# A change to a kernel

A Trainium2 kernel in Tile. Each change is traced through the code before it is run; then its result is given, and at the end why.

## The inputs

From the reference program:

~~~python
D_MODEL = 1024
BATCH = 1
SEQ = 1024
DEPTH = 2
HEAD_DIM = 64
NSA_HEADS = 8
NSA_GROUPS = 2
NSA_HPG = NSA_HEADS // NSA_GROUPS
CMP_BLOCK = 32
CMP_STRIDE = 16
CMP_HIDDEN = 256
SEL_BLOCK = 64
N_SEL = 8
WINDOW = 512
FORCE_BONUS = 1e4
DSA_HEADS = 8
IDX_HEADS = 4
IDX_DIM = 64
DSA_TOPK_MAX = 256
Q_BLOCK = 128
N_BUCKETS = 32
T5_MAX_DIST = 128
N_ATTN_HEADS = NSA_HEADS + DSA_HEADS
LRU_WIDTH = 512
LRU_BLOCKS = 8
LRU_BLOCK_DIM = LRU_WIDTH // LRU_BLOCKS
CONV_WIDTH = 4
LRU_C = 8.0
MLSTM_HEADS = 4
MLSTM_DIM = 128
MLSTM_WIDTH = MLSTM_HEADS * MLSTM_DIM
MLSTM_CHUNK = 64
PLE_DIM = 256
RMS_EPS = 1e-6
NEG = -1e30
N_EVEN = (DEPTH + 1) // 2
N_ODD = DEPTH // 2
NSA_WIDTH = NSA_HEADS * HEAD_DIM
DSA_WIDTH = DSA_HEADS * HEAD_DIM
NSA_KV = NSA_GROUPS * HEAD_DIM
ATTN_SPLITS = (NSA_WIDTH, 6 * NSA_KV, 3 * NSA_HEADS, NSA_WIDTH,
               DSA_WIDTH, HEAD_DIM, HEAD_DIM, IDX_HEADS * IDX_DIM, IDX_DIM, IDX_HEADS, DSA_WIDTH)
ATTN_IN = sum(ATTN_SPLITS)
~~~

The reference program's inputs, by name, type and shape:

~~~text
x: float32 [1, 1024, 1024]
p: float32 [2, 1, 1024, 256]
norm_g: float32 [2, 1024]
final_g: float32 [1024]
ple_w: float32 [2, 256, 1024]
ple_gate_w: float32 [2, 1024, 1024]
t5_table: float32 [32, 16]
attn_w_in: float32 [1, 1024, 3292]
attn_w_out: float32 [1, 1024, 1024]
cmp_pos_k: float32 [1, 32, 64]
cmp_w1_k: float32 [1, 2048, 256]
cmp_w2_k: float32 [1, 256, 64]
cmp_pos_v: float32 [1, 32, 64]
cmp_w1_v: float32 [1, 2048, 256]
cmp_w2_v: float32 [1, 256, 64]
rec_w_in: float32 [1, 1024, 3592]
rec_w_out: float32 [1, 1024, 1024]
lru_conv_w: float32 [1, 4, 512]
lru_conv_b: float32 [1, 512]
lru_wa: float32 [1, 8, 64, 64]
lru_ba: float32 [1, 512]
lru_wx: float32 [1, 8, 64, 64]
lru_bx: float32 [1, 512]
lru_lambda: float32 [1, 512]
mlstm_conv_w: float32 [1, 4, 1024]
mlstm_conv_b: float32 [1, 1024]
mlstm_b_i: float32 [1, 4]
mlstm_b_f: float32 [1, 4]
~~~

## The kernel

This version passes the check below. Parts that the changes do not touch are left out, as marked.

~~~python
import math
from contextlib import ExitStack
import numpy as np
import concourse.bass as bass
import concourse.tile as tile
from concourse import mybir
from concourse._compat import with_exitstack
F32 = mybir.dt.float32
F32R = mybir.dt.float32r
BF = mybir.dt.bfloat16
I32 = mybir.dt.int32
AF = mybir.ActivationFunctionType
OP = mybir.AluOpType
AX = mybir.AxisListType
S = 1024
D = 1024
KT = 8
NT = 8
BIG = 1e30
INF = 3e38
AHEAD, MID = 6, 2
STEPS = (2, 3)
WARM = 14
LOAD, PREP = 1, 5
LB = 5
GAP = 6
FILL = (0, 0, 0, 1)
PT = 6
LATER = (((40, 30), (80, 30)), ((40, 30), (40, 30), (0, 0)))
HOLD = {1: 4, 2: 5}
PRI = 0
TINY = 1.1754943508222875e-38
EPS = 1e-6
C_ID, C_W, C_CM, C_FORCE, C_ANY, C_TRI, C_LAST, C_MLC, C_END = 0, 128, 512, 640, 768, 769, 897, 1025, 1153
def rd(ap):
    return ap.bitcast(F32)
class Pinned:
    def __init__(self, tc, eng):
        self.tc, self.eng = tc, eng
    def __getattr__(self, name):
        def call(*args, **kw):
            return self.tc.keep_in_program_order(getattr(self.eng, name)(*args, **kw))
        return call
@with_exitstack
def trunk_kernel(ctx: ExitStack, tc: tile.TileContext, a, out):
    nc = tc.nc
    T, V, A, G = nc.tensor, nc.vector, nc.scalar, nc.gpsimd
    const = ctx.enter_context(tc.tile_pool(name="const", bufs=1))
    wq = nc.gpsimd
    h1 = ctx.enter_context(tc.tile_pool(name="h1", bufs=8))
    dram = ctx.enter_context(tc.tile_pool(name="dram", bufs=1, space=bass.MemoryType.DRAM))
    def wide(pool, shape, dt=F32, name="wide"):
        return pool.tile(list(shape), dt, name=name, tag="wide")
    def tmp(dt=F32, name="tmp", shape=(128, 512)):
        return tmpp.tile(list(shape), dt, name=name, tag="tmp")
    def mm2(name="mm2"):
        return psum.tile([128, 1024], F32, name=name, tag="mm", bufs=2)
    def mm1(name="mm1"):
        return psum.tile([128, 512], F32, name=name, tag="m1", bufs=3)
    def mmn(name):
        return psum.tile([128, 512], F32, name=name, tag="n1", bufs=1)
    scopes = {}
    def enter(name, **kw):
        scopes[name] = ExitStack()
        return scopes[name].enter_context(tc.tile_pool(name=name, reuse_waits="tile", **kw))
    def leave(*names):
        for n in names:
            scopes.pop(n).close()
# ... lines 69 to 72 left out
    bigp = enter("big", bufs=7)
    wts, stage = enter("wts", bufs=3), 3
    small = enter("small", bufs=1)
    tmpp = enter("tmp0", bufs=5)
    def big(dt=F32, name="big", shape=(128, 1024)):
        return bigp.tile(list(shape), dt, name=name, tag="big")
    def key(dt=F32R, name="key"):
        return l0.tile([128, 1024], dt, name=name, tag="key", bufs=5)
    cst = const.tile([128, 128], F32, name="cst")
    cst0 = l0.tile([128, C_TRI - C_W], F32, name="cst0")
    ident = cst[:, C_ID:C_ID + 128]
    gn = const.tile([128, 3, KT], F32, name="gn")
    ones = const.tile([128, 1], F32, name="ones")
    V.memset(ones, 1.0)
    zero = const.tile([128, 1], F32, name="zero")
    V.memset(zero, 0.0)
    junkc = const.tile([128, 1], F32, name="junkc")
    lo, hi = slice(0, 64), slice(64, 128)
    def split(h, l, src, eng=V):
        A.activation(h, src, AF.Copy)
        eng.tensor_tensor(l, src, rd(h), op=OP.subtract)
    HALF = (slice(0, 512), slice(512, 1024))
    def square_sum(x, acc):
        sq = tmp(name="sq")[:, :x.shape[1]]
        A.activation(sq, x, AF.Square)
        if acc is None:
            return sq
        V.tensor_tensor(sq, acc, sq, OP.add)
        return sq
    def rstd(parts, table):
        ps = mmn("ps_ss")
        n = parts[0].shape[1] // 128
        for t in range(n):
            for j, acc in enumerate(parts):
                T.matmul(ps[:, t:t + 1], acc[:, t * 128:(t + 1) * 128], ones, start=j == 0, stop=j == len(parts) - 1)
        v = small.tile([128, 3, n], F32, name="rs", bufs=2)
        V.tensor_scalar(v[:, 0], ps[:, :n], 1.0 / D, EPS, op0=OP.mult, op1=OP.add)
# ... lines 110 to 116 left out
        for _ in range(1 if table else 3):
# ... lines 118 to 122 left out
    def along(v):
        r = mmn("ps_rs")
        for t in range(v.shape[1]):
            T.matmul(r[:, t * 128:(t + 1) * 128], v[:, t:t + 1].to_broadcast([128, 128]), ident, start=True, stop=True)
        return r
    def halves(pool, name):
        w = [wide(pool, (128, 2, 2, 512), F32R, name) for _ in range(KT // 2)]
        return [(w[k // 2][:, k % 2, 0], w[k // 2][:, k % 2, 1]) for k in range(KT)]
    def scaled(x, g, k, h, l):
        A.activation(h, x, AF.Copy, scale=gn[:, g, k:k + 1])
        V.scalar_tensor_tensor(l, x, gn[:, g, k:k + 1], rd(h), op0=OP.mult, op1=OP.subtract)
    def norms(acc, cols, rows, i, table=False, later=0):
        c = rstd(acc, table)
        V.tensor_copy(cols[:, i * 4:i * 4 + 4], c)
        with tc.high_priority(offset=-later):
            A.activation(rows[:, HALF[i]], along(c), AF.Copy)
    def weights(src, shape, dst=None, space=None):
        a, b = shape
        wh, wl = dst or (wts.tile([128, 1024], F32R, name="wh", tag="wh"),
                         wts.tile([128, 1024], F32R, name="wl", tag="wl"))
        step = max(1, 512 // b)
        for i in range(0, a, step):
            m = min(step, a - i) * b
            w = space or wts.tile([128, 512], F32, name="w", tag="w", bufs=stage)
            wq.dma_start(w[:, :m].rearrange("p (a b) -> p a b", b=b), src[:, i:min(a, i + step)])
            split(wh[:, i * b:i * b + m], wl[:, i * b:i * b + m], w[:, :m], G)
        return [(wh[:, i * b:i * b + b], wl[:, i * b:i * b + b]) for i in range(a)]
    def mm3(ps, wh, wl, xh, xl, first, last):
        T.matmul(ps, wh, xh, start=first, stop=False)
        T.matmul(ps, wh, xl, start=False, stop=False)
        T.matmul(ps, wl, xh, start=False, stop=last)
    def proj(src, X, nk=KT, w=None):
        w = w or weights(src, (nk, 128))
        ps = mm2("ps_proj")
        for c, sl in enumerate(HALF):
            for k in range(nk):
                mm3(ps[:, sl], *w[k], *X[c][k], k == 0, k == nk - 1)
        return ps
    def tokens(X, t, k):
        sl = slice(t % 4 * 128, t % 4 * 128 + 128)
        h, l = X[t // 4][k]
        return h[:, sl], l[:, sl]
    def pair(dt=F32R, n=("kh", "kl")):
        return big(dt, n[0]), big(dt, n[1])
    def times_norm(ps, scale=1.0):
        for sl in HALF:
            t = tmp(name="pn")
            V.scalar_tensor_tensor(t, ps[:, sl], scale, nrow[:, sl], op0=OP.mult, op1=OP.mult)
            yield sl, t
    def stack_q(ps, dst):
        for sl, t in times_norm(ps):
            for e in range(2):
                own, oth = slice(e * 64, e * 64 + 64), slice(64 - e * 64, 128 - e * 64)
                A.activation(dst[e][own, sl], t[own], AF.Copy)
                V.tensor_tensor(dst[e][oth, sl], t[own], rd(dst[e][own, sl]), OP.subtract)
    def stack_k(t, own, kh, kl):
        oth = slice(64 - own.start, 128 - own.start)
        A.activation(kh[own], t[own], AF.Copy)
        A.activation(kh[oth], t[own], AF.Copy)
        V.tensor_tensor(kl[own], t[own], rd(kh[own]), OP.subtract)
        V.tensor_tensor(kl[oth], t[own], rd(kh[own]), OP.subtract)
    def stack_hl(t, own, k):
        oth = slice(64 - own.start, 128 - own.start)
        A.activation(k[own], t[own], AF.Copy)
        V.tensor_tensor(k[oth], t[own], rd(k[own]), OP.subtract)
    nc.gpsimd.dma_start(gn, a["gn"])
    nc.gpsimd.dma_start(cst, a["cst"][:, :C_W])
    nc.gpsimd.dma_start(cst0, a["cst"][:, C_W:C_TRI])
    wbx = xp.tile([128, 4224], F32R, name="wbx", tag="x")
    wb = []
    ncol = const.tile([128, NT], F32, name="ncol")
    nrow = const.tile([128, S], F32, name="nrow")
    A.activation(ncol[:, :1], zero, AF.Sqrt)
    X = [halves(h1, "x0") for _ in range(2)]
    xin, win = [], []
    def load_x(i, k):
        x = key(F32, "x") if len(xin) < 5 else big(name="x")
        xin.append(x.rearrange("p (a b) -> p a b", a=2))
        nc.sync.dma_start(xin[-1], a["x"][k:k + 2, :, HALF[i]].rearrange("k p s -> p k s"))
    def load_wb(w, n):
        w = w[:, :n * 348].rearrange("p (a b) -> p a b", a=n)
        nc.sync.dma_start(w, a["wb"][:, len(win):len(win) + n, :])
        win.extend(w[:, j] for j in range(n))
    load_x(0, 0)
    for j in range(2):
        load_wb(wts.tile([128, 512], F32, name="w", tag="w", bufs=stage), 1)
    load_x(0, 2)
    load_wb(small.tile([128, 1024], F32, name="wb", tag="bt"), 2)
    load_x(0, 4)
    load_wb(big(name="wb"), 2)
    load_x(0, 6)
    load_wb(big(name="wb"), 2)
    for k in range(0, KT, 2):
        load_x(1, k)
    idle = rel.tile([128, 512], BF, name="idle", tag="relu")
    V.memset(idle, 0.0)
    ps = mmn("ps_idle")
    for _ in range(WARM):
        T.matmul(ps, idle[:, :128], idle, start=True, stop=True)
    PV, PA = Pinned(tc, V), Pinned(tc, A)
    part = lambda i, k: xin[4 * i + k // 2][:, k % 2]
    def scale_tile(i, k):
        h, l = X[i][k]
        PA.activation(h, part(i, k), AF.Copy, scale=gn[:, 0, k:k + 1])
        PV.scalar_tensor_tensor(l, part(i, k), gn[:, 0, k:k + 1], rd(h), op0=OP.mult, op1=OP.subtract)
    def square(i, k, acc):
        sq = tmp(name="sq")
        PA.activation(sq, part(i, k), AF.Square)
        if acc is not None:
            PV.tensor_tensor(sq, acc, sq, OP.add)
        return sq
    for k in range(KT):
        b = wbx[:, k * 696:k * 696 + 696] if k < 6 else big(F32R, "wb")
        wb.append((b[:, :348], b[:, 348:696]))
        PA.activation(wb[k][0], win[k], AF.Copy)
        G.tensor_tensor(wb[k][1], win[k], rd(wb[k][0]), op=OP.subtract)
        scale_tile(0, k)
    acc = None
    for k in range(KT):
        acc = square(0, k, acc)
        scale_tile(1, k)
    norms([acc], ncol, nrow, 0, True)
    acc = None
    for k in range(KT):
        acc = square(1, k, acc)
    norms([acc], ncol, nrow, 1, True)
    tok = l0.tile([128, NT, 348], F32, name="tok")
    gate, wi = tok[:, :, 320:344], tok[:, :, 344:]
    banks = [m[:, sl] for m in (mm2("ps_tok"), mm2("ps_tok")) for sl in HALF] + [mm1("ps_tok") for _ in range(3)]
    for t in range(NT):
        ps = banks[t] if t < 7 else mm2("ps_tok")
        for k in range(KT):
            mm3(ps[:, :348], *tokens(X, t, k), *wb[k], k == 0, k == KT - 1)
        A.activation(tok[:, t], ps[:, :348], AF.Copy, scale=ncol[:, t:t + 1])
    A.activation(gate, gate, AF.Sigmoid)
    A.activation(junkc, gate[:, NT - 1, :1], AF.Exp)
    V.tensor_scalar(wi, wi, 0.0625, None, op0=OP.mult)
    sm = small.tile([128, 288], F32, name="sm")
    nc.sync.dma_start(sm, a["sm"])
    pos, w2 = sm[:, :32].rearrange("p (a b) -> p a b", a=2), sm[:, 32:288].rearrange("p (a b c) -> p a b c", a=2, b=2)
    t5 = tmp(name="t5", shape=(96, 32))
    nc.sync.dma_start(t5, a["t5"])
    tb = small.tile([96, 16], F32, name="tb")
    tbb = small.tile([97, 16], BF, name="tbb")
    tbp = small.tile([96, 16], BF, name="tbp")
    ohb = small.tile([97, 2, 383], BF, name="ohb", tag="bt")
    nc.gpsimd.dma_start(ohb, a["oh"])
    V.memset(tbb[96:97], BIG)
    V.tensor_tensor(tb, t5[:, 16:], t5[:, :16], OP.subtract)
    for c in range(3):
        V.tensor_copy(tbp, tb)
        V.tensor_copy(tbb[c * 32:c * 32 + 32], tbp[c * 32:c * 32 + 32])
        V.tensor_tensor(tb, tb, tbp, OP.subtract)
    bd = dram.tile([16, 128, 385], F32, name="bd")
    bd1 = dram.tile([16, 384], F32, name="bd1")
    ps = mm1("ps_b")
    T.matmul(ps[:16, :383], tbb, ohb[:, 1], start=True, stop=True)
    brow = tmp(name="brow", shape=(16, 384))
    A.activation(brow[:, :383], ps[:16, :383], AF.Copy)
    nc.sync.dma_start(bd1[:, :383], brow[:, :383])
    for g in range(0, 16, 4):
        nc.scalar.dma_start(bd[g:g + 4, :, :383].rearrange("h p c -> p h c"),
                          bd1[g:g + 4, :383].unsqueeze(0).to_broadcast([128, 4, 383]))
    biasc = l0.tile([128, 8, 120], F32, name="biasc")
    G.memset(biasc[:, :, :48], 0.0)
    G.memset(biasc[:, :, 63:], BIG)
    ps = mm1("ps_bc")
    for i in range(15):
        c = i - 8
        T.matmul(ps[:, i * 16:(i + 1) * 16], ohb[:, 0, 96 - 16 * c:224 - 16 * c], tbb, start=True, stop=True)
    A.activation(biasc[:, :, 48:63], ps[:, :240].rearrange("p (j h) -> p h j", h=16)[:, :8], AF.Copy)
    qi = []
    for c in range(2):
        q2 = pair(n=("qi", "qi"))
        stack_q(proj(a["wa"][c], X), q2)
        qi += q2
    ps = proj(a["wa"][2], X)
    ki, kb = pair(), key()
    for sl, t in times_norm(ps):
        stack_k(t, lo, ki[0][:, sl], ki[1][:, sl])
        stack_hl(t, hi, kb[:, sl])
    def fetched(c):
        wh, wl = (wts.tile([128, 1024], F32R, name=n, tag=n) for n in ("wh", "wl"))
        parts = []
        for i in range(2):
            sl = slice(i * 512, i * 512 + 512)
            w = wts.tile([128, 512], F32, name="w", tag="w", bufs=stage)
            wq.dma_start(w.rearrange("p (a b) -> p a b", b=128), a["wa"][c][:, i * 4:i * 4 + 4])
            def part(w=w, sl=sl):
                PA.activation(wh[:, sl], w, AF.Copy)
                G.tensor_tensor(wl[:, sl], w, rd(wh[:, sl]), op=OP.subtract)
            parts.append(part)
        return [(wh[:, k * 128:k * 128 + 128], wl[:, k * 128:k * 128 + 128]) for k in range(KT)], parts
    chunks = list(range(7, 23)) + [3, 4, 6, 5]
    got = [fetched(chunks[0]), fetched(chunks[1])]
    ready = [f for _, parts in got for f in parts]
    xall = xp.tile([128, 4224], F32, name="xall", tag="x")
    mall = l0.tile([128, 4224], BF, name="mall")
    xs, ms = {}, {}
    POOL = ()
    for t in range(2, NT):
        n = 128 * (t + 1)
        xs[t] = xall[:, 64 * t * (t + 1) - 384:64 * t * (t + 1) - 384 + n]
        ms[t] = mall[:, 64 * t * (t + 1) - 384:64 * t * (t + 1) - 384 + n]
        for h in range(4):
            for c in range(0, n, 512):
                m = min(512, n - c)
                ps = mm1("ps_idx")
                for i in range(2):
                    T.matmul(ps[:, :m], qi[h][:, t * 128:(t + 1) * 128], ki[i][:, c:c + m], start=i == 0, stop=i == 1)
                x = xs[t][:, c:c + m]
                e = V
                r = rel.tile([128, 512], F32, name="relu", tag="relu")
                PA.activation(r[:, :m], ps[:, :m], AF.Relu)
                if h == 0:
                    e.tensor_scalar(x, r[:, :m], wi[:, t, 0:1], None, op0=OP.mult)
                else:
                    e.scalar_tensor_tensor(x, r[:, :m], wi[:, t, h:h + 1], x, op0=OP.mult, op1=OP.add)
        if ready:
            ready.pop(0)()
        V.tensor_tensor(xs[t][:, n - 128:], xs[t][:, n - 128:], cst0[:, C_CM - C_W:C_CM - C_W + 128], OP.add)
    qd = dram.tile([4, NT, 64, 2, 4, 128], F32, name="qd")
    zd = dram.tile([8, 128, S], F32, name="zd")
    ks, kw = [key(), key()], [key(), key()]
    def keys_of_groups(t, dst, sl):
        stack_hl(t, lo, dst[0][:, sl])
        stack_hl(t, hi, dst[1][:, sl])
    ACT_T = (2, 5, 7)
    thr = const.tile([128, 6], F32, name="thr")
    for t in range(2, NT):
        V.memset(thr[:, t - 2:t - 1], 128 * (t + 1) - (511.5 if t in ACT_T else 255.5))
    cnt = const.tile([128, 6], F32, name="cnt")
    pre = const.tile([128, 6], I32, name="pre")
    cand = const.tile([128, 6], I32, name="cand")
    ncand = const.tile([128, 6], F32, name="ncand")
    keep = const.tile([128, 6], I32, name="keep")
    kth = const.tile([128, 6], F32, name="kth")
    junk = xp.tile([128, 1024], BF, name="junk")
    junka = xp.tile([128, 1024], mybir.dt.int8, name="junka")
    bigc = const.tile([128, 1], F32, name="bigc")
    V.memset(bigc, BIG)
    def count(x, thresh, op, dst):
        PV.tensor_scalar(junk[:, :x.shape[1]], x, thresh, None, op0=op, op1=OP.add, accum_out=dst)
    def search_step(bit, fill):
        PV.tensor_scalar(cand, pre, 1 << bit, None, op0=OP.bitwise_xor)
        for t in range(2, NT):
            j = slice(t - 2, t - 1)
            c = cand[:, j].bitcast(F32)
            if t in ACT_T:
                PA.activation(junka[:, :128 * (t + 1)], xs[t], AF.Sign, bias=c, scale=-1.0, accum_out=cnt[:, j])
            else:
                count(xs[t], c, OP.is_lt, cnt[:, j])
        for f in fill:
            f()
        PV.tensor_tensor(keep, cnt, thr, OP.is_le)
        PV.copy_predicated(pre, keep, cand)
    def search_end():
        PV.tensor_scalar(ncand, pre.bitcast(F32), -1.0, None, op0=OP.mult)
        PV.tensor_tensor(kth, pre.bitcast(F32), ncand, OP.max)
        PV.tensor_scalar(kth, kth, TINY, None, op0=OP.is_ge)
        PV.tensor_tensor(kth, kth, pre.bitcast(F32), OP.mult)
    def choose(t):
        j = slice(t - 2, t - 1)
        n = 128 * (t + 1)
        w = big(name="tk")
        PV.tensor_scalar(w[:, :n], xs[t], kth[:, j], INF, op0=OP.is_lt, op1=OP.mult)
        PV.tensor_tensor_reduce(w[:, :n], w[:, :n], xs[t], 1.0, INF, OP.add, OP.min, kth[:, j])
        count(xs[t], kth[:, j], OP.is_gt, cnt[:, j])
        PV.tensor_scalar(cnt[:, j], cnt[:, j], -1.0, 256.0, op0=OP.mult, op1=OP.add)
        PV.tensor_scalar(junk[:, :n], xs[t], kth[:, j], None, op0=OP.is_equal)
        rank = w
        PV.tensor_tensor_scan(rank[:, :n], junk[:, :n], zero.to_broadcast([128, n]), 0.0, op0=OP.add, op1=OP.max)
        PV.scalar_tensor_tensor(rank[:, :n], rank[:, :n], cnt[:, j], junk[:, :n], op0=OP.is_le, op1=OP.mult)
        PV.scalar_tensor_tensor(xs[t], xs[t], kth[:, j], rank[:, :n], op0=OP.is_gt, op1=OP.add)
        A.activation(ms[t], xs[t], AF.Identity, bias=bigc, scale=-BIG)
    def store_q(c, q2, t0, n):
        for i in range(2):
            for e in range(2):
                nc.sync.dma_start(qd[c // 2, t0:t0 + n, :, i, (c % 2) * 2 + e, :].rearrange("t d q -> d t q"),
                                  rd(q2[i][e * 64:e * 64 + 64, :n * 128]).rearrange("d (t q) -> d t q", t=n))
    def half_proj(ps, w, i, out):
        for k in range(KT):
            mm3(ps, *w[k], *X[i][k], k == 0, k == KT - 1)
        V.tensor_tensor(out, ps, nrow[:, HALF[i]], OP.mult)
    def q_done(c, t):
        q2 = pair(n=("qst", "qst"))
        PA.activation(q2[0], t, AF.Copy)
        G.tensor_tensor(q2[1], t, rd(q2[0]), op=OP.subtract)
        store_q(c, q2, 0, NT)
    def z_done(c, t):
        PA.activation(t, t, AF.Silu)
        nc.sync.dma_start(zd[c], t)
    for t in range(2, NT):
        count(xs[t], 0.0, OP.is_ge, cnt[:, t - 2:t - 1])
    PV.tensor_scalar(pre, cnt, 255.5, -1.0, op0=OP.is_lt, op1=OP.mult)
    bits = list(range(30, -1, -1))
    ends = [[2], [7], [6], [5], [4, 3]]
    todo = []
    for n, c in enumerate(chunks[:16]):
        ps = proj(None, X, w=got[n][0])
        if n + 2 < len(chunks):
            got.append(fetched(chunks[n + 2]))
            todo += got[-1][1]
        m = min(len(bits), STEPS[n % len(STEPS)])
        for i in range(m):
            k = -(-len(todo) // (m - i))
            search_step(bits.pop(0), todo[:k])
            todo = todo[k:]
        for f in todo:
            f()
        if not bits:
            if m:
                search_end()
# ... lines 436 to 438 left out
        if c < 15:
            PV.scalar_tensor_tensor(t, ps, -0.125, nrow, op0=OP.mult, op1=OP.mult)
            todo = [lambda c=c, t=t: q_done(c - 7, t)]
        else:
            PV.tensor_tensor(t, ps, nrow, OP.mult)
            todo = [lambda c=c, t=t: z_done(c - 15, t)]
    for f in todo:
        f()
    blk = [[], []]
    def blocks_of(w, ps):
        src = []
        for g in range(2):
            own = slice(g * 64, g * 64 + 64)
            k2 = big(name="kc2")
            V.tensor_tensor(k2[lo], ps[own], nrow[own], OP.mult)
            A.activation(k2[hi, :1023], k2[lo, 1:], AF.Copy)
            src.append(k2)
        for q in range(2):
            bt = big(name="blk")
            b = bt.rearrange("p (l g c) -> p l g c", l=8, g=2)
            V.memset(b[:, :, :, 63:], 0.0)
            for g in range(2):
                k2 = src[g][:]
                win = bass.AP(tensor=k2.tensor, offset=k2.offset + q * 16, ap=[k2.ap[0], [2, 8], [16, 63]])
                V.tensor_tensor(b[:, :, g, :63], win,
                                pos[:, w, q * 8:q * 8 + 8].unsqueeze(2).to_broadcast([128, 8, 63]), OP.add)
            blk[w].append(bt)
    kcs = l0.tile([128, 128], F32R, name="kcs")
    vc2 = l0.tile([128, 2, 128], F32, name="vc2")
    G.memset(vc2[lo, :, 64:], 0.0)
    G.memset(vc2[hi, :, :64], 0.0)
    def compress(w):
        ps = mm1("ps_hid")
        for q in range(4):
            w1 = big(name="w1", shape=(128, 4, 256))
            nc.sync.dma_start(w1, a["w1"][w][:, q * 4:q * 4 + 4, :])
            for i in range(4):
                j = q * 4 + i
                T.matmul(ps[:, :256], blk[w][j // 8][:, (j % 8) * 128:(j % 8) * 128 + 128], w1[:, i],
                         start=j == 0, stop=j == 15)
        hid = tmp(name="hid", shape=(128, 256))
        A.activation(hid, ps[:, :256], AF.Tanh, scale=0.5)
        V.scalar_tensor_tensor(hid, hid, 1.0, ps[:, :256], op0=OP.add, op1=OP.mult)
        pt = mm1("ps_hidt")
        for c in range(2):
            T.transpose(pt[:, c * 128:(c + 1) * 128], hid[:, c * 128:(c + 1) * 128], ident)
        hidt = tmp(name="hidt", shape=(128, 2, 128))
        A.activation(hidt.rearrange("p a b -> p (a b)"), pt[:, :256], AF.Copy, scale=0.5)
        ps = mm1("ps_cmp")
        if w == 0:
            for c in range(2):
                T.matmul(ps[:64, :128], w2[:, 0, c, :], hidt[:, c, :], start=c == 0, stop=c == 1)
            stack_hl(ps[:, :128], lo, kcs)
        else:
            for c in range(2):
                T.matmul(ps[:, :64], hidt[:, c, :], w2[:, 1, c, :], start=c == 0, stop=c == 1)
            for g in range(2):
                A.activation(vc2[lo, g, :64], ps[g * 64:g * 64 + 64, :64], AF.Copy)
                A.activation(vc2[hi, g, 64:], ps[g * 64:g * 64 + 64, :64], AF.Copy)
    def first_keys(w, dst):
        ps, t = mm2("ps_kw")[:, :512], small.tile([128, 512], F32, name="kwp", tag="bt")
        half_proj(ps, w, 0, t)
        keys_of_groups(t, dst, HALF[0])
    def prefetch(c):
        w, parts = fetched(c)
        for f in parts:
            f()
        return w
    ps = proj(None, X, w=got[16][0])
    wkw = prefetch(6)
    for t in ends[0]:
        choose(t)
    blocks_of(0, ps)
    ps = proj(None, X, w=got[17][0])
    wks = prefetch(5)
    compress(0)
    blocks_of(1, ps)
    first_keys(wkw, kw)
    compress(1)
    first_keys(wks, ks)
    leave("tmp0", "small", "wts", "big", "rel", "xp", "ps0")
    small = enter("att", bufs=2)
    wts, stage = enter("wfirst", bufs=1, side="right"), 1
    def pieces(src, space=None):
        w = []
        for i in (0, 4):
            v = wts.tile([128, 2, 512], F32R, name="wf", tag="wf", bufs=2)
            w += weights(src[:, i:i + 4], (4, 128), (v[:, 0], v[:, 1]), space if i else None)
        return w
    psum = enter("ps1", bufs=1, space=bass.MemoryType.PSUM)
    wm = cst0[:, :384]
    def scores(t, g, h, q, keys, k0, far, near, scale, vi):
        n = 128 * (t + 1) - k0
        nf = max(0, 128 * (t - 1) - k0)
        L = small.tile([128, 1024], F32, name="L", bufs=LB)
        st = small.tile([128, 4], F32, name="st", bufs=8)
        prev = INF
        k = 0
        cut = [0, n] if n <= 512 else [0, min(512, nf), n]
        for c, m in zip(cut, np.diff(cut).tolist()):
            s = psum.tile([128, 512], F32, name="ps_s", tag="s", bufs=3)
# ... lines 540 to 559 left out
    def transposed(L, t, k0):
        nk = t + 1 - k0 // 128
        ps = []
        for b in range(0, nk, 4):
            m = min(4, nk - b)
            pt = psum.tile([128, 512], F32, name="ps_pt", tag="pt", bufs=3)
            for i in range(m):
                T.transpose(pt[:, i * 128:(i + 1) * 128], L[:, (b + i) * 128:(b + i + 1) * 128], ident)
            p = small.tile([128, 512], F32, name="pt", bufs=PT)
            A.activation(p[:, :m * 128], pt[:, :m * 128], AF.Copy)
            ps += [p[:, i * 128:(i + 1) * 128] for i in range(m)]
        return ps
    def weighted(pair, O, last):
        nk = len(pair[0][0])
        for i in range(nk):
            for ps, d in pair:
                h, vi = d["h"], d["vi"]
                c = h // 2 + (2 if vi == 4 else 0)
                T.matmul(O[(h % 2) * 64:(h % 2) * 64 + 64, c * 128:c * 128 + 128],
                         tok[:, d["k0"] // 128 + i, vi * 64:vi * 64 + 64], ps[i],
                         start=False, stop=last and i == nk - 1, skip_group_check=True)
    def compressed(g, t, q):
        s = psum.tile([128, 512], F32, name="ps_c", tag="c", bufs=1)
# ... lines 583 to 586 left out
        pc = small.tile([128, 4, 64], F32, name="pc")
        st = small.tile([128, 4, 4], F32, name="stc")
# ... lines 589 to 591 left out
        V.tensor_reduce(st[:, 0], pc, AX.X, OP.min)
        G.tensor_tensor(pc, pc, bc(st[:, 0]), op=OP.subtract)
        A.activation(pc, pc, AF.Exp, scale=-1.0)
        if t >= 4:
# ... lines 596 to 605 left out
        else:
            V.tensor_tensor(pc, pc, bc(st[:, 2]), OP.mult)
            V.scalar_tensor_tensor(pc, pc, TINY, pc, op0=OP.is_ge, op1=OP.mult)
            w = small.tile([128, 160], F32, name="imp")
# ... lines 610 to 619 left out
        pt = psum.tile([128, 512], F32, name="ps_ct", tag="c", bufs=1)
        for i in range(2):
            T.transpose(pt[:, i * 128:(i + 1) * 128], pc[:, 2 * i:2 * i + 2].rearrange("p h c -> p (h c)"), ident)
        p = small.tile([128, 256], F32, name="pct", bufs=1)
        A.activation(p, pt[:, :256], AF.Copy)
        return p, sel
    class Block:
        pass
    bias = {}
    def load(p, t):
        u = Block()
        u.t, u.p, u.q = t, p, {}
        for g in (p, 2 + p):
            u.q[g] = small.tile([128, 2, 4, 128], F32R, name="q", bufs=4)
            for e in range(2):
                nc.sync.dma_start(rd(u.q[g][e * 64:e * 64 + 64]), qd[g, t])
            if g not in bias:
                bias[g] = small.tile([128, 4, 256], F32, name="bias", bufs=4)
                nc.sync.dma_start(bias[g], bass.AP(tensor=bd.tensor, offset=bd.offset + g * 4 * 128 * 385 + 127,
                                                     ap=[[384, 128], [128 * 385, 4], [1, 256]]))
        u.z = small.tile([128, 4, 128], F32, name="z")
# ... lines 641 to 643 left out
    def prepare(u):
# ... lines 645 to 649 left out
        same = lambda v: v
        u.cmp, sel = compressed(g, t, u.q[g])
        k0 = max(0, t - 4) * 128
        w0 = 0 if t >= 4 else 128
        win, chosen, dsa = [], [], []
        for h in range(4):
            mul = lambda b: gate[:, t, (g * 4 + h) * 3 + b:(g * 4 + h) * 3 + b + 1]
            near = bias[g][:, h, 256 - nn:]
            win.append(dict(g=g, h=h, keys=kw[g], k0=k0, near=near, scale=mul(2), vi=2 + g,
                            far=lambda x, y: (wm[:, w0 + x:w0 + y], same)))
            def sel_mask(near=near):
                nm = small.tile([128, 256], F32, name="nm", bufs=3)
                G.tensor_tensor(blocks(nm[:]), blocks(near),
                                sel[:, nf // 64:n // 64].unsqueeze(2).to_broadcast([128, 4, 64]), op=OP.add)
                return nm
            if sel is None:
                more = dict(near=near, far=lambda x, y: (zero.to_broadcast([128, y - x]), same))
            else:
                more = dict(near=sel_mask, far=lambda x, y: (
                    sel[:, x // 64:y // 64].unsqueeze(2).to_broadcast([128, (y - x) // 64, 64]), blocks))
            chosen.append(dict(g=g, h=h, keys=ks[g], k0=0, scale=mul(1), vi=g, **more))
            near = bias[2 + g][:, h, 256 - nn:]
            def top_mask(near=near):
                nm = small.tile([128, 256], F32, name="nm", bufs=3)
                G.tensor_tensor(nm, near, ms[t][:, nf:n], op=OP.add)
                return nm
            dsa.append(dict(g=2 + g, h=h, keys=kb, k0=0, near=top_mask if t >= 2 else near, scale=None, vi=4,
                            far=lambda x, y: (ms[t][:, x:y], same)))
        u.heads = win[:2] + dsa[:2] + win[2:] + dsa[2:] + chosen
        for d in u.heads:
            d["t"], d["q"] = t, u.q[d["g"]]
    def begin(u):
        u.O = psum.tile([128, 512], F32, name="ps_o", tag="o", bufs=1)
        T.matmul(u.O[:, :256], vc2[:, u.p], u.cmp, start=True, stop=False, skip_group_check=True)
    Y = [{}, {}]
    def finish(u):
        c, p = u.t // 4, u.p
        sl = slice(u.t % 4 * 128, u.t % 4 * 128 + 128)
        y = small.tile([128, 4, 128], F32, name="y")
        V.tensor_tensor(y, u.O.rearrange("p (a b) -> p a b", a=4), u.z, OP.mult)
        for i, k in enumerate((2 * p, 4 + 2 * p)):
            if k not in Y[c]:
                Y[c][k] = wide(h1, (128, 2, 2, 512), F32R, "y")
            h, l = Y[c][k][:, :, 0, sl], Y[c][k][:, :, 1, sl]
            A.activation(h, y[:, 2 * i:2 * i + 2], AF.Copy)
            G.tensor_tensor(l, y[:, 2 * i:2 * i + 2], rd(h), op=OP.subtract)
    def attention():
        fw = pieces(a["wa"][6], small.tile([128, 512], F32, name="fill", bufs=1))
        order = [(p, t) for t in range(NT) for p in range(2)]
        with tc.high_priority(offset=1000):
            blocks = [load(*order[0])]
        prepare(blocks[0])
        units = [(u, k) for u in range(len(order)) for k in range(12)]
        pend = {}
        def projections():
            w = fw
            todo = [(kw, 6, 1), (ks, 5, 1)]
            for n, (kind, c, i) in enumerate(todo):
                ps = psum.tile([128, 512], F32, name="ps_fill", tag="pt", bufs=3)
                t = small.tile([128, 512], F32, name="fill", bufs=1)
# ... lines 710 to 715 left out
                for _ in range(GAP):
                    yield
                w = pieces(a["wa"][todo[n + 1][1]] if n + 1 < len(todo) else a["wo"][0, 0])
                for _ in range(GAP):
                    yield
            nonlocal_w.append(w)
        nonlocal_w = []
        fill = projections()
        def mask(j):
            if j < len(units):
                i, k = units[j]
                d = blocks[i].heads[k]
                if callable(d["near"]):
                    d["near"] = d["near"]()
        mask(0)
        mask(1)
        for j in range(len(units) + AHEAD):
            for _ in range(FILL[min(j, len(FILL) - 1)]):
                next(fill, None)
            if j < len(units):
                i, k = units[j]
                mask(j + 2)
                pend[j] = scores(**blocks[i].heads[k])
                if k == LOAD and i + 1 < len(order):
                    blocks.append(load(*order[i + 1]))
                if k == PREP and i + 1 < len(order):
                    prepare(blocks[i + 1])
            b = j - AHEAD + MID
            if 0 <= b < len(units):
                i, k = units[b]
                d = blocks[i].heads[k]
# ... lines 747 to 757 left out
        return nonlocal_w[0]
    wq = nc.sync
    first = attention()
    leave("ps1", "att", "l0")
    h2 = ctx.enter_context(tc.tile_pool(name="h2", bufs=8, reuse_waits="tile"))
    Y = [[(Y[c][k // 2 * 2][:, k % 2, 0], Y[c][k // 2 * 2][:, k % 2, 1]) for k in range(KT)] for c in range(2)]
    def sub_layer_end(l, Y, xin, consume, first=None):
        x1 = [halves(h2, "x1") for c in range(2)]
        for c in range(KT):
            ps = proj(a["wo"][l, c], Y, w=first if c == 0 else None)
            for i, sl in enumerate(HALF):
                xr = tmp(name="xr")
# ... lines 770 to 772 left out
        pe = ple.tile([128, 2, 2, 2, 512], F32R, name="pe")
        P = [[(pe[:, c, k, 0], pe[:, c, k, 1]) for k in range(2)] for c in range(2)]
# ... lines 775 to 782 left out
        def gated(c, ps, pp, i, lo, n, acc, last=False):
            x = xo[c][:, i * 512 + lo:i * 512 + lo + n]
            h, l = (rd(v[:, lo:lo + n]) for v in x1[i][c])
            if last:
                s = tmp(name="sg")[:, :n]
# ... lines 788 to 796 left out
            return square_sum(x, acc)
        def embed(pp, w, i, sl=slice(0, 512)):
            for k in range(2):
                mm3(pp, *w[k], *(x[:, sl] for x in P[i][k]), k == 0, k == 1)
        def gate_sum(ps, w, i, sl=slice(0, 512)):
            for k in range(KT):
                mm3(ps, *w[k], *(x[:, sl] for x in x1[i][k]), k == 0, k == KT - 1)
        def embed_weights(c):
            v = ple.tile([128, 2, 256], F32R, name="wple", bufs=2)
            return weights(a["plew"][l, c], (2, 128), (v[:, 0], v[:, 1]))
        held = {}
        def hold(c):
            dst = None
            if c < 6:
                v = wide(h1, (128, 2, 1024), F32R, "wg")
                dst = v[:, 0], v[:, 1]
            v = ple.tile([128, 2, 256], F32R, name="wheld", bufs=4)
            held[c] = weights(a["plew"][l, c], (2, 128), (v[:, 0], v[:, 1])), weights(a["gatew"][l, c], (KT, 128), dst)
        def both_weights(c):
            return embed_weights(c), weights(a["gatew"][l, c], (KT, 128))
        ahead = [both_weights(0)]
        for c in range(4):
            if c < 3:
                ahead.append(both_weights(c + 1))
            if c in HOLD:
                hold(HOLD[c])
# ... lines 823 to 829 left out
        for c in range(4, 8):
            if c not in held:
                hold(c)
        for i, lo, n in ((0, 0, 512), (1, 0, 512)) if l == 0 else ((0, 0, 512), (1, 0, 256), (1, 256, 256)):
            acc, sl = accs[i][:, lo:lo + n], slice(lo, lo + n)
            for c in (4, 5, 6, 7) if i == 0 else (6, 7, 4, 5):
                t, pp = mm2("ps_gate"), mm1("ps_ple")
                gate_sum(t[:, :n], held[c][1], i, sl)
                embed(pp[:, :n], held[c][0], i, sl)
                acc = gated(c, t[:, :n], pp[:, :n], i, lo, n, acc, c == 5 and lo > 0)
            with tc.high_priority(offset=-LATER[l][i + lo // 256][0]):
                consume(i, lo, n, xo, xpair, acc if lo else [acc])
    xd = dram.tile([KT, 128, S], F32, name="xd")
    X = []
    def next_layer(i, lo, n, x, xpair, acc):
        X.append(halves(h2, "x1n"))
        for c in range(KT):
            nc.sync.dma_start(xd[c, :, HALF[i]], x[c][:, HALF[i]])
            scaled(x[c][:, HALF[i]], 1, c, *X[i][c])
        norms(acc, ncol, nrow, i, later=LATER[0][i][1])
    wts, stage = enter("wts", bufs=2), 2
    psum = enter("ps2", bufs=1, space=bass.MemoryType.PSUM)
    tmpp = enter("tmp1", bufs=6)
# ... lines 853 to 859 left out
    vx = l1.tile([128, NT, 4, 129], F32, name="vx")
    G.memset(vx[:, :, :, 128:], 1.0)
    lif = l1.tile([128, NT, 8], F32, name="lif")
# ... lines 863 to 869 left out
    for half in range(2):
        for grp in range(2):
            n = 264 - 8 * grp
            for t in range(half * 4, half * 4 + 4):
# ... lines 874 to 876 left out
                A.activation(vx[:, t, 2 - 2 * grp:4 - 2 * grp, :128], ps[:, :256].rearrange("p (h e) -> p h e", h=2),
                             AF.Copy, scale=ncol[:, t:t + 1])
                if grp == 0:
                    V.tensor_scalar(lif[:, t], ps[:, 256:264], ncol[:, t:t + 1], None, op0=OP.mult)
    cst1 = l1.tile([128, C_END - C_TRI], F32, name="cst1")
    nc.sync.dma_start(cst1, a["cst"][:, C_TRI:])
    vec = l1.tile([128, 3, 4], F32, name="vec")
    nc.sync.dma_start(vec, a["vecs"])
    cw = l1.tile([128, 12, 5], F32, name="cw")
    nc.sync.dma_start(cw[:, :4], a["convc"])
    nc.sync.dma_start(cw[:, 4:], a["convd"])
    bif = l1.tile([128, 8], F32, name="bif")
# ... lines 889 to 904 left out
    QK = 0.25 * 128 ** -0.5
    N32 = NT * 4
    lf = l1.tile([128, NT, 4], F32, name="lf")
    li = l1.tile([128, NT, 4], F32, name="li")
# ... lines 909 to 919 left out
    for sl in HALF:
        row.append(tmp(name="row"))
        A.activation(row[-1][:4], pr[0][:4, sl], AF.Copy)
        V.tensor_tensor_scan(row[-1][:4], row[-1][:4], pr[1][:4, sl], row[0][:4, 511:] if len(row) > 1 else 0.0,
                             op0=OP.add, op1=OP.max)
    bm = l1.tile([128, 2, N32], F32, name="bm")
    ps = mm1("ps_bm")
    T.matmul(ps[:, :N32], cst1[:, C_TRI - C_TRI:C_TRI - C_TRI + 128], flat(lf), start=True, stop=True)
    V.tensor_copy(bm[:, 0], ps[:, :N32])
    ps = mm1("ps_m")
# ... lines 930 to 932 left out
    ps = mm1("ps_last")
    T.matmul(ps[:, :2 * N32], cst1[:, C_LAST - C_TRI:C_LAST - C_TRI + 128], flat(bm), start=True, stop=True)
    lastv = l1.tile([128, 2, N32], F32, name="lastv")
    V.tensor_copy(flat(lastv), ps[:, :2 * N32])
    b_, m_, bl_, ml_ = bm[:, 0], bm[:, 1], lastv[:, 0], lastv[:, 1]
    gt = l1.tile([128, 6, N32], F32, name="gt")
    PREV, U, AS, WK, KEEP, EMN = range(6)
    mp = l1.tile([128, N32], F32, name="mp")
    V.memset(mp[:, :4], 0.0)
    V.tensor_copy(mp[:, 4:], ml_[:, :N32 - 4])
    V.tensor_tensor(gt[:, U], b_, m_, OP.subtract)
    V.tensor_tensor(gt[:, PREV], gt[:, U], mp, OP.add)
    V.tensor_tensor(gt[:, AS], flat(li), b_, OP.subtract)
    V.tensor_tensor(gt[:, WK], bl_, ml_, OP.subtract)
    V.tensor_tensor(gt[:, KEEP], gt[:, WK], mp, OP.add)
    V.tensor_tensor(gt[:, WK], gt[:, WK], gt[:, AS], OP.add)
# ... lines 949 to 953 left out
    def rec(dt=F32, name="rec"):
        return rgp.tile([128, 512], dt, name=name, tag="rec", bufs=4)
    def conv(ps, c, half, x):
        w = tmp(name="cin", shape=(128, 515))
        if half:
            V.tensor_tensor(w, ps[:, 509:], nrow[:, 509:], OP.mult)
        else:
            V.memset(w[:, :3], 0.0)
            V.tensor_tensor(w[:, 3:], ps[:, :512], nrow[:, :512], OP.mult)
        A.activation(x, w[:, 3:], AF.Identity, bias=cw[:, c, 4:5], scale=cw[:, c, 3:4])
        for i in range(3):
            V.scalar_tensor_tensor(x, w[:, i:i + 512], cw[:, c, i:i + 1], x, op0=OP.mult, op1=OP.add)
        return x
    s8 = softplus_of_minus(vec[:, 2], l1.tile([128, 5, 4], F32, name="spl"))
    V.tensor_scalar(s8, s8, -8.0, None, op0=OP.mult)
    V.tensor_scalar(vec[:, 1], vec[:, 1], 0.5, None, op0=OP.mult)
    v = rgp.tile([128, 2, 1024], F32R, name="gws")
# ... lines 971 to 976 left out
    for c in range(4):
        ps = proj(a["ra"][c], X)
        late = []
        for half, sl in enumerate(HALF):
# ... lines 981 to 983 left out
            if half == 0:
                ahead = proj(a["ra"][4 + c], X)
            pg = [mm1("ps_g"), mm1("ps_g")]
            for i in range(2):
                mm3(pg[i], *gws[i * 4 + c], xh, xl, True, True)
            A.activation(r[:, sl], pg[0], AF.Sigmoid, bias=vec[:, 0, c:c + 1])
            late.append(pg[1])
        for half, sl in enumerate(HALF):
            A.activation(ig[:, sl], late[half], AF.Tanh, scale=0.5, bias=vec[:, 1, c:c + 1])
            V.scalar_tensor_tensor(x[:, sl], ig[:, sl], 1.0, x[:, sl], op0=OP.add, op1=OP.mult)
        h = hs[c]
        A.activation(ig, r, AF.Tanh, scale=s8[:, c:c + 1])
        A.activation(r, r, AF.Exp, scale=s8[:, c:c + 1])
        A.activation(h, r, AF.Square)
        V.scalar_tensor_tensor(h, h, 1.0, ig, op0=OP.add, op1=OP.mult)
        A.activation(h, h, AF.Sqrt, scale=-0.25)
        V.tensor_tensor(x, x, h, OP.mult)
        V.tensor_tensor_scan(h, r, x, 0.0, op0=OP.mult, op1=OP.add)
        v = wide(h1, (128, 2, S), F32, "qk")
        for i in range(2):
            ps = proj(a["ra"][8 + c], X) if i else ahead
            for half, sl in enumerate(HALF):
                y = conv(ps, 4 + 4 * i + c, half, tmp(name="conv"))
# ... lines 1007 to 1010 left out
    C = l1.tile([128, 4, 129], F32, name="C")
    ht = [wide(h1, (128, 2, S), F32, "ht") for _ in range(2)]
    ht = [ht[c // 2][:, c % 2] for c in range(4)]
    for t in range(NT):
        sl = slice(t * 128, (t + 1) * 128)
        col = lambda k, h: gt[:, k, t * 4 + h:t * 4 + h + 1]
        h4 = lambda x: x.rearrange("p (h e) -> p h e", h=4)
# ... lines 1018 to 1020 left out
        e = small.tile([128, 512], F32, name="e", tag="e")
# ... lines 1022 to 1027 left out
        V.scalar_tensor_tensor(e, pS, QK, e, op0=OP.mult, op1=OP.mult)
        num = small.tile([128, 4, 129], F32, name="num")
        for p in range(2):
            if t:
                pi = mm1("ps_i")
                for h in (2 * p, 2 * p + 1):
                    o = pi[:, (h % 2) * 256:(h % 2) * 256 + 129]
                    T.matmul(o, qk[h][:, sl], C[:, h], start=True, stop=True)
                    A.activation(num[:, h], o, AF.Copy, scale=col(PREV, h))
            pn = mm1("ps_n")
            for h in (2 * p, 2 * p + 1):
# ... lines 1039 to 1046 left out
        d = small.tile([128, 2, 4], F32, name="den")
# ... lines 1048 to 1054 left out
        for h in range(4):
            T.transpose(pt[:, h * 128:(h + 1) * 128], num[:, h, :128], ident)
            A.activation(ht[h][:, sl], pt[:, h * 128:(h + 1) * 128], AF.Copy)
        if t < NT - 1:
            pk = mm1("ps_k")
            for h in range(4):
                T.transpose(pk[:, h * 128:(h + 1) * 128], qk[4 + h][:, sl], ident)
            kw_ = small.tile([128, 512], F32, name="kw", tag="e")
# ... lines 1063 to 1074 left out
    Y = [[], []]
    for p in range(4):
# ... lines 1077 to 1080 left out
        for c in (2 * (p % 2), 2 * (p % 2) + 1):
            if p >= 2:
                ps = proj(a["ra"][16 + c], X)
                for sl, g in times_norm(ps):
                    A.activation(g, g, AF.Tanh, scale=0.5)
# ... lines 1086 to 1096 left out
        sl = slice(i * 512 + lo, i * 512 + lo + n)
# ... lines 1098 to 1101 left out
        with tc.high_priority(offset=-LATER[1][i + lo // 256][1]):
# ... lines 1103 to 1118 left out
_NAMES = ["x", "p", "gn", "cst", "oh", "sm", "t5", "wa", "wb", "w1", "wo", "plew", "gatew",
# ... lines 1120 to 1145 left out
def _layout(i):
    o = {}
    tiles = lambda w: w.reshape(-1, 128, w.shape[-1])
    chunks = lambda w: np.ascontiguousarray(
        w.reshape(w.shape[0] // 128, 128, w.shape[1] // 128, 128).transpose(2, 1, 0, 3))
# ... lines 1151 to 1160 left out
    wb = np.concatenate([cols(896, 128), cols(1152, 128), cols(2392, 64), cols(1280, 24), cols(2776, 4)], 1)
    o["wb"] = tiles(wb).transpose(1, 0, 2)
# ... lines 1163 to 1167 left out
    o["t5"] = np.concatenate([np.tile(i["t5_table"], (3, 1)), np.tile(i["t5_table"][31], (96, 1))], 1)
# ... lines 1169 to 1184 left out
def kernel(**inputs):
# ... lines 1186 to 1189 left out
    for name, arr in _layout({k: np.asarray(v) for k, v in inputs.items()}).items():
        arrays[f"in_{name}_dram"] = arr
        aps[name] = nc.dram_tensor(f"in_{name}_dram", arr.shape, mybir.dt.from_np(arr.dtype), kind="ExternalInput").ap()
    out = nc.dram_tensor("out_0_dram", (KT, 128, S), F32, kind="ExternalOutput").ap()
# ... lines 1194 to 1196 left out
    got = np.asarray(r.results[0]["out_0_dram"])
    return np.ascontiguousarray(got.reshape(D, S).T)[None]
~~~

## The check

Each version is built for the chip and then run in the instruction-level simulator with its race detector on. The run must end, and the outputs must be finite and agree with the reference within bounds. A version can fail by a data race, a semaphore race, a deadlock, NaN or inf, wrong values, a read of memory that it has not written, or a refusal by the build. The simulator fills memory that was never written with NaN and refuses most reads of bytes that still belong to an earlier tile. Tile gives a tile its slot at its first write; tiles of one tag take their slots in the order in which the code first writes them, while other ready work may be reordered; a deadlock over slots is found when the kernel is built. The race detector takes semaphore waits and drains, with what follows from them, as order. Queue order serves between TensorE's matmuls and transposes, except in the row-tile case below; on another engine it does not order a compute instruction's write after an earlier compute instruction's read, whatever the distance. It also counts as data races, when nothing orders them, two engines on one PSUM bank and 32-partition quadrant, reads included; two matmuls from different row tiles of one tiling mode into one bank and quadrant; and two Pool instructions in which different Q7 cores both read or both write the same 16 partitions, the cores being counted from each operand's start partition. A wait on an engine's compute instruction covers its earlier compute instructions. Most reads of SBUF or PSUM bytes last written under another tensor's name are refused, padding included.

## Change 1, to the kernel above

~~~diff
--- before.py
+++ after.py
@@ -219,7 +219,7 @@
     ps = mmn("ps_idle")
     for _ in range(WARM):
         T.matmul(ps, idle[:, :128], idle, start=True, stop=True)
-    PV, PA = Pinned(tc, V), Pinned(tc, A)
+    PV, PA, PG = Pinned(tc, V), Pinned(tc, A), Pinned(tc, G)
     part = lambda i, k: xin[4 * i + k // 2][:, k % 2]
     def scale_tile(i, k):
         h, l = X[i][k]
@@ -235,7 +235,7 @@
         b = wbx[:, k * 696:k * 696 + 696] if k < 6 else big(F32R, "wb")
         wb.append((b[:, :348], b[:, 348:696]))
         PA.activation(wb[k][0], win[k], AF.Copy)
-        G.tensor_tensor(wb[k][1], win[k], rd(wb[k][0]), op=OP.subtract)
+        PG.tensor_tensor(wb[k][1], win[k], rd(wb[k][0]), op=OP.subtract)
         scale_tile(0, k)
     acc = None
     for k in range(KT):
@@ -246,6 +246,24 @@
     for k in range(KT):
         acc = square(1, k, acc)
     norms([acc], ncol, nrow, 1, True)
+    def fetched(c):
+        wh, wl = (wts.tile([128, 1024], F32R, name=n, tag=n) for n in ("wh", "wl"))
+        parts = []
+        for i in range(2):
+            sl = slice(i * 512, i * 512 + 512)
+            w = wts.tile([128, 512], F32, name="w", tag="w", bufs=stage)
+            PG.dma_start(w.rearrange("p (a b) -> p a b", b=128), a["wa"][c][:, i * 4:i * 4 + 4])
+            def part(w=w, sl=sl):
+                PA.activation(wh[:, sl], w, AF.Copy)
+                PG.tensor_tensor(wl[:, sl], w, rd(wh[:, sl]), op=OP.subtract)
+            parts.append(part)
+        return [(wh[:, k * 128:k * 128 + 128], wl[:, k * 128:k * 128 + 128]) for k in range(KT)], parts
+    def prefetch(c):
+        w, parts = fetched(c)
+        for f in parts:
+            f()
+        return w
+    wi3 = [prefetch(c) for c in range(3)]
     tok = l0.tile([128, NT, 348], F32, name="tok")
     gate, wi = tok[:, :, 320:344], tok[:, :, 344:]
     banks = [m[:, sl] for m in (mm2("ps_tok"), mm2("ps_tok")) for sl in HALF] + [mm1("ps_tok") for _ in range(3)]
@@ -294,25 +312,13 @@
     qi = []
     for c in range(2):
         q2 = pair(n=("qi", "qi"))
-        stack_q(proj(a["wa"][c], X), q2)
+        stack_q(proj(None, X, w=wi3[c]), q2)
         qi += q2
-    ps = proj(a["wa"][2], X)
+    ps = proj(None, X, w=wi3[2])
     ki, kb = pair(), key()
     for sl, t in times_norm(ps):
         stack_k(t, lo, ki[0][:, sl], ki[1][:, sl])
         stack_hl(t, hi, kb[:, sl])
-    def fetched(c):
-        wh, wl = (wts.tile([128, 1024], F32R, name=n, tag=n) for n in ("wh", "wl"))
-        parts = []
-        for i in range(2):
-            sl = slice(i * 512, i * 512 + 512)
-            w = wts.tile([128, 512], F32, name="w", tag="w", bufs=stage)
-            wq.dma_start(w.rearrange("p (a b) -> p a b", b=128), a["wa"][c][:, i * 4:i * 4 + 4])
-            def part(w=w, sl=sl):
-                PA.activation(wh[:, sl], w, AF.Copy)
-                G.tensor_tensor(wl[:, sl], w, rd(wh[:, sl]), op=OP.subtract)
-            parts.append(part)
-        return [(wh[:, k * 128:k * 128 + 128], wl[:, k * 128:k * 128 + 128]) for k in range(KT)], parts
     chunks = list(range(7, 23)) + [3, 4, 6, 5]
     got = [fetched(chunks[0]), fetched(chunks[1])]
     ready = [f for _, parts in got for f in parts]
@@ -499,11 +505,6 @@
         ps, t = mm2("ps_kw")[:, :512], small.tile([128, 512], F32, name="kwp", tag="bt")
         half_proj(ps, w, 0, t)
         keys_of_groups(t, dst, HALF[0])
-    def prefetch(c):
-        w, parts = fetched(c)
-        for f in parts:
-            f()
-        return w
     ps = proj(None, X, w=got[16][0])
     wkw = prefetch(6)
     for t in ends[0]:
~~~

### Trace

1. The diff, hunk by hunk.
- Hunk 1 adds `PG = Pinned(tc, G)`, a program-order wrapper over `nc.gpsimd`.
- Hunk 2 sends the eight `wb` low-part subtractions through `PG`.
- Hunk 3 moves `fetched` and `prefetch` above `tok`. The weight DMA becomes `PG.dma_start` (it was `wq.dma_start`) and the split's subtract becomes `PG.tensor_tensor`. It adds `wi3 = [prefetch(c) for c in range(3)]`. Tags touched: `wh`, `wl` (3 slots each) and `w` (`bufs=stage`, 3).
- Hunk 4 makes the three projections 0, 1, 2 take `w=wi3[c]`, and removes the old `fetched`.
- Hunk 5 removes the old `prefetch`.

2. Names. `PA`, `PG`, `wts`, `stage`, `a` and `KT` all exist before the new definitions. `stage` is 3 from `wts, stage = enter("wts", bufs=3), 3`. The later `prefetch(6)` and `prefetch(5)` still see the moved function. `proj(None, X, w=wi3[c])` takes `w or weights(...)`; `wi3[c]` is a nonempty list, so `src=None` is never used. This closes.

3. Operands and engine. The Pool subtract reads `w` and `wh` and writes `wl`, all SBUF, as `split(..., G)` did for chunks 0 to 2. No PSUM operand appears. The DMA is F32 to F32 on the gpsimd queue, and `wq` was already `nc.gpsimd` there, so no cast and no new queue. Shapes: `w` viewed as (128, 4, 128) against `a["wa"][c][:, i*4:i*4+4]`, twice, which covers 8 blocks. This closes.

4. Are the weights equal in value? The old route for chunks 0 to 2 was `weights(src, (8,128))`: step 4, two pieces of 512 columns, an ACT Copy into `wh`, a subtract into `wl`. The new route writes the same halves. Every column of `wh` and `wl` is written by parts 0 and 1 before the matmuls read them. Values match.

5. Slots of `w` at the early prefetch. The `w` tiles in code order: #1 and #2 come from `load_wb` (k = 0, 1). `wi3` then takes #3 to #8.
- `prefetch(0)`: DMA into #3 (third slot), DMA into #4 (slot of #1). #1 is released after `PA.activation(wb[0][0], ...)` and `PG.tensor_tensor(wb[0][1], ...)`, both earlier in program order. Then its two parts run.
- `prefetch(1)`: #5 needs #2, whose readers are the k = 1 `wb` ops, earlier. #6 needs #3, read by part 0 of chunk 0, earlier.
- `prefetch(2)`: #7 needs #4, #8 needs #5; both have their readers earlier.
Pinning the Pool stream therefore costs nothing here: every wait points backwards.

6. Slots of `wh` and `wl`. Chunks 0, 1 and 2 fill the three slots. Chunk 7 is the fourth and must wait for the matmuls of `proj(None, X, w=wi3[0])`. Its first write is `PA.activation(wh[:, sl], w, AF.Copy)` in a `ready` part, which the code places after all three projections. The matmuls depend on `X` and on PSUM slots, none of which need a chunk 7 write. This wait also points backwards.

7. Next, the pair of fetches before the index loop: `got = [fetched(chunks[0]), fetched(chunks[1])]`. Neither call runs its parts; they go into `ready`. Each call issues two DMAs:
- `fetched(7)`: DMA into #9 and #10.
- `fetched(8)`: DMA into #11 and #12.
The previous holders are #6, #7 and #8. Tile #9 takes the slot of #6, #10 that of #7, #11 that of #8; all were read by `prefetch` parts earlier in code. Tile #12 is the fourth with three slots, so it takes the slot of #9.

8. Who releases #9? Its readers are in part 0 of chunk 7: `PA.activation(wh[:, sl], w, AF.Copy)` and `PG.tensor_tensor(wl[:, sl], w, rd(wh[:, sl]), op=OP.subtract)`. That part runs at `ready.pop(0)()` inside the `for t in range(2, NT)` loop, first at t = 2, after both `fetched` calls in the code.

9. Question: can that Pool subtract go ahead of the DMA into #12? Before the change the DMA was plain `wq.dma_start` and the subtract plain `G.tensor_tensor`; neither was pinned, so other ready work could be placed first: the split of #9, then the DMA into #12. Now both go through `Pinned`, whose call wraps the result in `self.tc.keep_in_program_order(...)`. Both are on the gpsimd engine, and in program order the DMA comes first. So:
- `PG.dma_start` into #12 waits for the release of #9;
- that release needs the `PG.tensor_tensor` reading #9;
- that subtract is held behind the `PG.dma_start` into #12.
This is a cycle, with no other release of a `w` slot: #10 and #11 also have only later Pool readers, and tiles of one tag take slots in code order.

10. Could a DMA escape the pin? `Pinned.__getattr__` wraps any method, `dma_start` included, and the instruction is issued on the Pool queue. The slot wait belongs to the issuing side: the Trainium skill's DMA page says the DMA engines do not wait on semaphores, and any such wait happens on the issuing sequencer before dispatch. So even as emitted, Pool would stall in front of the subtract.

11. The remaining places. In the search loop, `fetched(chunks[n + 2])` puts two DMAs in flight and `for f in todo: f()` empties the parts before the next fetch, so at most two `w` tiles are open and three slots suffice. `prefetch(6)` and `prefetch(5)` split at once. The `G.tensor_tensor` in `q_done` is unpinned. Only the four back-to-back fetches exceed the slots.

12. Races and values: Tile still makes the semaphores for the moved accesses, and step 4 shows equal values, so nothing else competes. The cycle of step 9 depends on no timing; it follows from three slots, four outstanding tiles and a pinned order. The forecast is a slot deadlock found while the kernel is built, at the DMA for the second half of chunk 8.

Verdict before the run: it deadlocks (chance of passing: 4 in 100).

### Result

The version deadlocked.

~~~text
DeadlockException: Deadlock detected!
Tile w_784 (needed by I-785, InstDMACopy from kernel.py::42) is waiting for a slot of tag 'w' (without tag= or offset=, a tile's tag is its name) of pool 'wts' (bufs=3); all of that tag's slots are held by w_776, w_778, w_782.
Tile ps_idx_962 (needed by I-963, InstMatmult from kernel.py::338) is waiting for a slot of tag 'm1' of pool 'ps0' (bufs=3); all of that tag's slots are held by ps_idx_944, ps_idx_950, ps_idx_956.
If the tiles on a line above must be live at the same time, raise bufs= for their tag or give some of them another tag.
  line 1195, in kernel: with tile.TileContext(nc) as tc:
~~~

## Trying a fix

Step 9 found it: w_784 is its #12, waiting for #9, whose subtract is pinned later; w_776, w_778 and w_782 are #9 to #11. ps_idx_962 follows: its holders' pinned Relu reads sit behind the copy of w_784. Chunk 8's fetch must follow chunk 7's first split.

~~~diff
--- before.py
+++ after.py
@@ -321,5 +321,5 @@
         stack_hl(t, hi, kb[:, sl])
     chunks = list(range(7, 23)) + [3, 4, 6, 5]
-    got = [fetched(chunks[0]), fetched(chunks[1])]
+    got = [fetched(chunks[0])]
     ready = [f for _, parts in got for f in parts]
     xall = xp.tile([128, 4224], F32, name="xall", tag="x")
@@ -347,4 +347,7 @@
         if ready:
             ready.pop(0)()
+        if t == 2:
+            got.append(fetched(chunks[1]))
+            ready += got[1][1]
         V.tensor_tensor(xs[t][:, n - 128:], xs[t][:, n - 128:], cst0[:, C_CM - C_W:C_CM - C_W + 128], OP.add)
     qd = dram.tile([4, NT, 64, 2, 4, 128], F32, name="qd")
~~~

At t = 2 the first part of chunk 7 now precedes both DMAs of chunk 8, so the pinned wait for #9 points backwards. Three slots suffice, no space is added, and the four parts still run at t = 2 to 5, before their projections. All pins stay. The remaining risk is a slot wait hidden later in the search loop or in left-out lines; its printed fetches hold at most two open w tiles. Chance of passing: 88 in 100.

The patched version passed the check.

The run confirms that moving chunk 8's fetch behind chunk 7's first part removes the deadlock; the patched version was not run on a chip. It cures the fault and keeps every pin. It gives up the early start of chunk 8's first DMA; the second had to wait for the slot of #9 in any case. "Chunk 8's fetch must follow chunk 7's first split" is too strong: with these pins, its second DMA alone must. No other printed fetch needs mending.

## Why change 1 failed

A slot of tag `w` is freed only after its tile's readers, and `keep_in_program_order` holds a pinned Pool subtract behind a pinned DMA that stands earlier in the code. A fourth DMA on three slots therefore cannot wait for such a subtract. The rule comes from the code, since the message does not name the subtract. The passing kernel had the same two fetches, but plain `wq.dma_start` and `G.tensor_tensor` let the subtract be placed first.

The trace in hindsight. The trace's forecast was right. Steps 7 to 9 decided it, and step 12 placed the stop at the second half of chunk 8.

Step 11 is loosely worded in "the four back-to-back fetches exceed the slots": there are two `fetched` calls, which issue four DMAs, as step 7 had counted. The trace did not foresee the `ps_idx` line, where PA likely backs up as well. The deadlock bears on the question of step 10: the subtract could not go ahead of the DMA and free a slot. Its remark on a stall of Pool after emission was not put to a run, since the failing version was never built. The patched version bears out the count of step 7: the same pins pass once a split stands between the fetches.

To carry over. When DMAs and the compute that frees their slots are both pinned to one engine's program order, count, at each such DMA, the tiles of that tag whose first write stands at or before it in the code and whose freeing instruction stands after it. More than `bufs` closes a cycle, even where the unpinned code with the same calls had passed.
